# A change to a kernel

A Trainium2 kernel in Tile. Each change is traced through the code before it is run; then its result is given, and at the end why.

## The inputs

From the reference program:

~~~python
D_MODEL = 1024
BATCH = 1
SEQ = 256
DEPTH = 2
N_EVEN = (DEPTH + 1) // 2
N_ODD = DEPTH // 2
EPS = 1e-6
GDN_HEADS = D_MODEL // 256
GDN_DK = 128
GDN_DV = 128
GDN_CONV = 4
GDN_CHUNK = 64
SB_HEADS = D_MODEL // 128
SB_DH = 64
SB_BLOCK = 128
RET_HEADS = D_MODEL // 256
RET_DK = 256
RET_DV = 512
RET_CHUNK = 128
ROPE_BASE = 10000.0
FFN_HIDDEN = ((8 * D_MODEL // 3 + 255) // 256) * 256
GDN_QK = GDN_HEADS * GDN_DK
GDN_VW = GDN_HEADS * GDN_DV
SB_W = SB_HEADS * SB_DH
HYB_SPLITS = (GDN_QK, GDN_QK, GDN_VW, GDN_VW, GDN_HEADS, GDN_HEADS, SB_W, SB_W, SB_W)
HYB_IN = sum(HYB_SPLITS)
CONV_CH = 2 * GDN_QK + GDN_VW
MIX_W = GDN_VW + SB_W
RET_QK = RET_HEADS * RET_DK
RET_VW = RET_HEADS * RET_DV
RET_SPLITS = (RET_QK, RET_QK, RET_VW, RET_VW)
RET_IN = sum(RET_SPLITS)
MIX_WIDTH = D_MODEL
LRU_WIDTH = MIX_WIDTH // 2
LRU_BLOCKS = 8
LRU_BLOCK_DIM = LRU_WIDTH // LRU_BLOCKS
CONV_WIDTH = 4
LRU_C = 8.0
N_HEADS = 8
HEAD_DIM = (MIX_WIDTH - LRU_WIDTH) // N_HEADS
def setup_inputs(seed=0):
    out = dict(first_inputs(seed))
    for name, value in second_inputs(seed + 1).items():
        if name != "x":
            out[name + "_2"] = value
    return out
def setup_inputs(seed=0):
    import zlib
    import numpy as np
    out = dict(_drawn_inputs(seed))
    spreads = {}
    factors = {'sb_q_norm': 4.908,
     'sb_k_norm': 5.047,
     'lru_ba_2': 24.877,
     'lru_bx_2': 8.0,
     'cmp_pos_k_2': 33.556,
     'cmpk_b1_2': 50.342,
     'cmpk_b2_2': 64.0,
     'cmp_pos_v_2': 4.536,
     'cmpv_b1_2': 6.725,
     'cmpv_b2_2': 4.46,
     'gn_lru_g_2': 5.456,
     'gn_nsa_g_2': 5.116}
    for name, (base, spread) in spreads.items():
        noise = np.random.default_rng([zlib.crc32(name.encode()), seed]).standard_normal(out[name].shape)
        drawn = base * np.exp(spread * noise) if base else spread * noise
        out[name] = __import__('jax').numpy.asarray(drawn.astype(out[name].dtype))
    for name, factor in factors.items():
        out[name] = (out[name] * factor).astype(out[name].dtype)
    return out
~~~

## The kernel

This version passes the check below. Parts that the changes do not touch are left out, as marked.

~~~python
import numpy as np
import contextlib
import concourse.bass as bass
import concourse.tile as tile
from concourse import mybir
D, T, HID, NE = 1024, 256, 2816, 22
PAR = []
for _l in range(2):
    PAR += [(f"ada_b{_l}", 48), (f"nm{_l}", 8), (f"nf{_l}", 8)]
PAR += [("hconv", 48), ("sbq", 1), ("sbk", 1)]
for _l in range(2):
    PAR += [(f"bin{_l}", 16), (f"cw{_l}", 16), (f"cb{_l}", 4), (f"ba{_l}", 4), (f"bx{_l}", 4),
            (f"lam{_l}", 4), (f"gl{_l}", 4), (f"gn{_l}", 4), (f"posk{_l}", 32), (f"posv{_l}", 32),
            (f"l1g{_l}", 8), (f"l1b{_l}", 8), (f"l2g{_l}", 8), (f"l2b{_l}", 8),
            (f"kb2{_l}", 1), (f"kw2{_l}", 64), (f"vw2{_l}", 64)]
ROW = [("alog", 4), ("dtb", 4), ("gnorm", 128)]
for _l in range(2):
    ROW += [(f"bvs{_l}", 128), (f"bvw{_l}", 128), (f"bg{_l}", 24), (f"vb2{_l}", 128),
            (f"kb1{_l}", 64), (f"vb1{_l}", 64)]
def _offsets(table):
    out, o = {}, 0
    for n, w in table:
        out[n] = (o, w)
        o += w
    return out, o
PAR_AT, NPAR = _offsets(PAR)
ROW_AT, NROW = _offsets(ROW)
def columns(v):
    return np.asarray(v).reshape(-1, 128).T
def fm_units(w):
    n = w.shape[1] // 128
    return w.reshape(8, 128, n, 128).transpose(2, 1, 0, 3).reshape(n, 128, 1024)
def tm_units(w, cols):
    kc = 1024 // cols
    n = w.shape[1] // cols
    return w.reshape(8 // kc, kc, 128, n, cols).transpose(3, 0, 2, 1, 4).reshape(n * 8 // kc, 128, 1024)
def _nsa_order():
    idx = []
    for c in range(4):
        idx += list(range(64 * c, 64 * c + 64)) + list(range(256 + 64 * c, 256 + 64 * c + 64))
    return np.array(idx)
def constants():
# ... lines 43 to 45 left out
    C = {}
# ... lines 47 to 56 left out
    G = {}
# ... lines 58 to 70 left out
    R = {}
# ... lines 72 to 85 left out
    N = {}
# ... lines 87 to 102 left out
def _const_arrays():
    arrs, at = {}, {}
    for name, parts in constants().items():
        o, cols = {}, 0
        for n, a in parts.items():
            o[n] = (cols, a.shape[1])
            cols += a.shape[1]
        arrs[name] = np.concatenate([np.asarray(a, np.float32) for a in parts.values()], axis=1)
        at[name] = o
    return arrs, at
def pack(I):
    I = {k: np.asarray(v) for k, v in I.items()}
    A, _ = _const_arrays()
# ... lines 116 to 204 left out
AF = mybir.ActivationFunctionType
ALU = mybir.AluOpType
PSUM = bass.MemoryType.PSUM
DRAM = bass.MemoryType.DRAM
ALPHA = 4.0 ** 0.25
GATE_UNIT = 2.0 ** 15
RAWS, BIGS = 3, 2
ALL_STAGES = ("hyb", "ffn0", "ret", "ffn1", "mix0", "peer0", "mix1", "peer1")
def weave(main, *others):
    for _ in main:
        for o in others:
            next(o, None)
    for o in others:
        for _ in o:
            pass
def twice(steps):
    for _ in steps:
        next(steps, None)
        yield
class Body:
    def __init__(self, tc, I, out, stages=ALL_STAGES):
        self.tc, self.nc, self.I, self.out, self.stages = tc, tc.nc, I, out, stages
        self.at = _const_arrays()[1]
    def par(self, name):
        o, w = PAR_AT[name]
        return self.PAR[:, o:o + w]
    def row(self, name):
        o, w = ROW_AT[name]
        return self.ROW[:, o:o + w]
    def con(self, name, t=None, table="k_base"):
        o, w = self.at[table][name]
        return (self.BASE if t is None else t)[:, o:o + w]
    def load_const(self, pool, table, after=None):
        a = self.I[table]
        t = pool.tile([128, a.shape[1]], F32, name=table)
        self.load(t, a, after)
        return t
    def load(self, t, a, after=None):
        if after is None:
            self.nc.scalar.dma_start(t, a)
        else:
            with self.tc.issue_after(after.ins):
                self.nc.sync.dma_start(t, a)
    def ps(self, shape, tag="r", dt=F32):
        return (self.PA if tag == "a" else self.PR).tile(shape, dt, name="ps_" + tag, tag=tag)
    def load2(self, ap, pool=None):
        t = (pool or self.RAW).tile([128, 2, 1024], F32, name="raw", tag="raw")
        self.last_load = self.nc.sync.dma_start(t, ap.rearrange("u p f -> p u f"))
        return t
    def load_pair(self, ap, pool=None, t=None):
        if t is None:
            t = (pool or self.RAW).tile([128, 2, 1024], F32, name="raw", tag="raw")
        self.last_load = self.nc.sync.dma_start(t.rearrange("p u f -> p (u f)"), ap)
        return t
    def split(self, src, n=1024, pool=None, tag="w"):
        hi = self.HL.tile([128, 1024], F32R, name="whi", tag="whi")
        lo = self.HL.tile([128, 1024], F32R, name="wlo", tag="wlo")
        with self.behind("act"):
            self.last_hi = self.nc.scalar.activation(hi[:, :n], src, AF.Copy)
        with self.behind("dve"):
            self.last_split = self.nc.vector.tensor_sub(lo[:, :n], src, hi[:, :n].bitcast(F32))
        return hi, lo
    def behind(self, engine):
        n, ins = self.fence[engine]
        self.fence[engine] = (n - 1, ins)
        return self.tc.issue_after(ins) if 0 <= n < self.FENCED else contextlib.nullcontext()
    def units(self, ap, n):
        for i in range(0, n, 2):
            t = self.load2(ap[i:i + 2])
            for j in range(2):
                yield self.split(t[:, j, :])
    def fm_product(self, out, unit):
        nc = self.nc
        whi, wlo = unit
        for k in range(8):
            a, b = whi[:, k * 128:(k + 1) * 128], wlo[:, k * 128:(k + 1) * 128]
            nc.tensor.matmul(out, a, self.hhi[:, k, :], start=(k == 0), stop=False)
            nc.tensor.matmul(out, a, self.hlo[:, k, :], start=False, stop=False)
            nc.tensor.matmul(out, b, self.hhi[:, k, :], start=False, stop=(k == 7))
# ... lines 284 to 296 left out
    def narrow(self, W, w, n):
        nc = self.nc
        hi = W.tile([128, 8 * n], F32R, name="nhi", bufs=1)
        lo = W.tile([128, 8 * n], F32R, name="nlo", bufs=1)
# ... lines 301 to 308 left out
        t = W.tile([n, 256], F32, name="narrow")
# ... lines 310 to 314 left out
        yield out
    def out_product(self, outs, unit, ahi, alo, first, last, tis=(0, 1), halves=(0, 1)):
        nc = self.nc
        whi, wlo = unit
        for ti in tis:
            xh, xl = ahi[:, ti * 128:(ti + 1) * 128], alo[:, ti * 128:(ti + 1) * 128]
            for half in halves:
                s = slice(half * 512, half * 512 + 512)
                nc.tensor.matmul(outs[ti][half], xh, whi[:, s], start=first, stop=False)
                nc.tensor.matmul(outs[ti][half], xh, wlo[:, s], start=False, stop=False)
            for half in halves:
                s = slice(half * 512, half * 512 + 512)
                nc.tensor.matmul(outs[ti][half], xl, whi[:, s], start=False, stop=last)
    def out_tail(self, acc, tail):
        for ti in range(2):
            for half in range(2):
                for i, (unit, ahi, alo) in enumerate(tail):
                    self.out_product(acc, unit, ahi, alo, False, i == len(tail) - 1, tis=(ti,), halves=(half,))
    def acc4(self):
        return [[self.ps([128, 512], "a") for _ in range(2)] for _ in range(2)]
    def rsqrt(self, pool, src, n, scale, eps, name):
        nc = self.nc
        r = pool.tile([128, n], F32, name=name)
        nc.vector.tensor_scalar(r, src, scale, eps, op0=ALU.mult, op1=ALU.add)
        nc.gpsimd.tensor_tensor(r, r, self.con("mhalf")[:, 0:1].to_broadcast([128, n]), op=ALU.pow)
        return r
    def rsqrt2(self, pool, halves, eps, name):
        nc = self.nc
        r = pool.tile([128, 1], F32, name=name)
        nc.vector.tensor_scalar(r, halves[:, 0:1], halves[:, 1:2], eps, op0=ALU.add, op1=ALU.add)
        nc.gpsimd.tensor_tensor(r, r, self.con("mhalf"), op=ALU.pow)
        return r
    def to_fm(self, src, nk, hi, lo, scale=None, bias=None, first=0, diag=None, fence=True, full=None):
        nc = self.nc
        p4 = {}
        for k in range(0, nk, 2):
# ... lines 351 to 359 left out
            pv = p4[k].rearrange("p a b c -> p a (b c)")
            d = slice(first + k, first + k + 2)
            if scale is None:
                act = nc.scalar.activation(hi[:, d, :], pv, AF.Copy)
                dve = nc.vector.tensor_sub(lo[:, d, :], pv, hi[:, d, :].bitcast(F32))
            else:
                f = self.WK.tile([128, 2, 256], F32, name="fmf", tag="fmf") if full is None else full[:, d, :]
# ... lines 367 to 374 left out
    def new_m(self):
        m = self.HT.tile([128, 2, 8, 256], F32R, name="mm", tag="hh")
        self.mhi, self.mlo = m[:, 0], m[:, 1]
    def new_h(self):
        self.hh = self.HT.tile([128, 2, 8, 256], F32R, name="hh", tag="hh")
        self.hhi, self.hlo = self.hh[:, 0], self.hh[:, 1]
    def x_to_h(self, full=None):
        self.new_h()
        if self.pending is None:
            self.to_fm(lambda ti, k: self.X[:, ti, k * 128:(k + 1) * 128], 8, self.hhi, self.hlo)
        else:
            z, g, b, diag, _ = self.pending
            self.to_fm(lambda ti, k: z[:, ti, k * 128:(k + 1) * 128], 8, self.hhi, self.hlo, scale=g, bias=b, diag=diag,
                       full=full)
    def x_norm(self, acc=None, gt=None, norm=True):
        nc = self.nc
        P = self.WK
        self.rms = []
        for ti in range(2):
            ss = P.tile([128, 2], F32, name="nss", tag="nss")
            for half in range(2):
                s = slice(half * 512, half * 512 + 512)
                x = self.X[:, ti, s]
                t = P.tile([128, 512], F32, name="gres", tag="gres")
# ... lines 399 to 403 left out
            if norm:
                r = self.rsqrt2(P, ss, 1e-6, "nrs")
                d = P.tile([128, 128], F32, name="nrd", tag=f"nrd{ti}", bufs=1)
                nc.vector.tensor_scalar(d, self.ident, r[:, 0:1], None, op0=ALU.mult)
                self.rms.append(d)
    def mod_norm(self, gain, sc, sh):
        nc = self.nc
        g = self.WK.tile([128, 8], F32, name="gsc", tag="gsc")
        for k in range(0, 8, 2):
            nc.vector.scalar_tensor_tensor(g[:, k:k + 2], sc[:, k:k + 2], 1.0, gain[:, k:k + 2], op0=ALU.add, op1=ALU.mult)
        if not self.rms:
            self.x_norm()
        self.new_h()
        self.to_fm(lambda ti, k: self.X[:, ti, k * 128:(k + 1) * 128], 8, self.hhi, self.hlo, scale=g, bias=sh,
                   diag=self.rms)
        self.rms = []
    def ada_steps(self, l, groups, paired=False, pool=None):
        nc = self.nc
        mod = self.mod.setdefault(l, {})
        for i in groups:
            mod[i] = self.MOD.tile([128, 8], F32, name=f"mod{l}_{i}")
        order = [(i, c) for c in range(0, 8, 2) for i in groups] if paired else [(i, c) for i in groups for c in range(0, 8, 2)]
        for i, c in order:
            m, j = mod[i], i * 8 + c
            t2 = self.load2(self.I["ada"][l, j:j + 2]) if pool is None else None
            for q in range(2):
                if pool is None:
                    t = t2[:, q, :]
                else:
                    t = pool.tile([128, 1024], F32, name="adr", bufs=3)
# ... lines 434 to 438 left out
    def gate_row(self, l, i):
        nc = self.nc
        t = self.GT.tile([128, 1024], F32, name="gt", tag="gt")
        for half in range(2):
            p = self.ps([128, 4, 128])
            for k in range(4):
                c = half * 4 + k
                nc.tensor.matmul(p[:, k, :], self.mod[l][i][:, c:c + 1].to_broadcast([128, 128]), self.ident,
                                 start=True, stop=True)
            nc.scalar.activation(t[:, half * 512:half * 512 + 512], p.rearrange("p a b -> p (a b)"), AF.Copy)
        return t
    def out_all(self, acc, ap, hi, lo, n, first=0):
        U = {}
        order = [(first + i) % n for i in range(n)]
        for i, c in enumerate(order):
            if c not in U:
# ... lines 455 to 462 left out
    def hyb(self):
        nc, tc, I = self.nc, self.tc, self.I
        m = self.mod[0]
        self.mod_norm(self.par("nm0"), m[1], m[0])
        with tc.tile_pool(name="hy", bufs=1) as P, tc.tile_pool(name="hw", bufs=2) as W:
            K = P.tile([128, I["k_hyb"].shape[1]], F32, name="k_hyb")
            con = lambda n: self.con(n, K, "k_hyb")
            one = self.con("one")
            ab = P.tile([128, 64], F32, name="hab")
            kq = P.tile([128, 4, 2, 256], F32, name="kq")
            cvT = P.tile([128, 4, 256], F32, name="cvT")
            sqk = P.tile([128, 2, 4, 256], F32, name="sqk")
            sv = P.tile([128, 2, 512], F32, name="sv")
            sg = P.tile([128, 2, 512], F32, name="sg")
            qbd = P.tile([128, 4, 2, 256], F32, name="qbd")
            hc = P.tile([128, 48], F32, name="hch")
            nc.vector.tensor_scalar(hc, self.par("hconv"), 0.5, None, op0=ALU.mult)
            U = self.units(I["hyb_fm"], 20)
            def conv(p, ch, dst):
                xb = W.tile([128, 260], F32, name="xb")
                nc.vector.memset(xb[:, 0:4], 0.0)
                nc.scalar.activation(xb[:, 4:260], p, AF.Copy)
                w = hc[:, ch * 4:ch * 4 + 4]
                acc = W.tile([128, 256], F32, name="cacc")
                nc.scalar.activation(acc, xb[:, 1:257], AF.Copy, scale=w[:, 0:1])
                for j in range(1, 4):
                    nc.vector.scalar_tensor_tensor(acc, xb[:, 1 + j:257 + j], w[:, j:j + 1], acc,
                                                   op0=ALU.mult, op1=ALU.add)
                nc.scalar.activation(xb[:, 4:260], acc, AF.Tanh)
                nc.vector.scalar_tensor_tensor(dst, xb[:, 4:260], 1.0, acc, op0=ALU.add, op1=ALU.mult)
            def squares(ss, src, cols, n):
                s = W.tile([128, 256], F32, name="sqr")
                nc.scalar.activation(s, src, AF.Square)
                def sums():
                    for ti in range(2):
                        nc.tensor.matmul(ss[:, ti, cols:cols + n], s[:, ti * 128:(ti + 1) * 128],
                                         one if n == 1 else self.con("ind2"), start=True, stop=True)
                return sums
# ... lines 501 to 524 left out
            shi = P.tile([128, 4, 256], F32R, name="shi")
            slo = P.tile([128, 4, 256], F32R, name="slo")
            gn2 = P.tile([128, 128], F32, name="gn2")
            nc.vector.tensor_scalar(gn2, self.row("gnorm"), 0.5, None, op0=ALU.mult)
            def others():
# ... lines 530 to 539 left out
                V = self.units(I["hyb_tm"], 8)
# ... lines 541 to 551 left out
                gq8 = P.tile([128, 1], F32, name="gq8")
                nc.vector.tensor_scalar(gq8, self.par("sbq"), 0.125, None, op0=ALU.mult)
                nc.gpsimd.memset(qbd, 0.0)
                for i in range(8):
                    rx = W.tile([128, 2, 2, 64], F32, name="rsx")
# ... lines 557 to 590 left out
            O, vb0 = [], []
            weave(self.gdn(P, W, con, gates, norms, kq, cvT, ready, O, vb0), others(), self.ada_steps(0, (2, 4, 3)))
            gt = self.gate_row(0, 2)
            self.new_m()
# ... lines 595 to 598 left out
            lo = [mlo[:, c, :] for c in range(4)] + [slo[:, c, :] for c in range(4)]
            self.out_all(acc, I["hyb_out"], hi, lo, 8, first=4)
            self.x_norm(acc, gt)
    def gdn_gates(self, P, pab):
        nc = self.nc
        xx = P.tile([128, 2, 4], F32, name="gx")
        nc.vector.tensor_add(xx, pab[:, :, 0:4], self.row("dtb")[:, None, :].to_broadcast([128, 2, 4]))
        ax = P.tile([128, 2, 4], F32, name="gax")
        nc.scalar.activation(ax, xx, AF.Abs)
        nc.scalar.activation(ax, ax, AF.Exp, scale=-1.0)
        ea = P.tile([128, 4], F32, name="gea")
        nc.scalar.activation(ea, self.row("alog"), AF.Exp)
        beta = P.tile([128, 2, 4], F32, name="gbeta")
# ... lines 612 to 616 left out
        g = P.tile([128, 2, 4], F32, name="gg")
# ... lines 618 to 623 left out
        gc = P.tile([128, 2, 2, 4], F32, name="gc")
        nc.vector.tensor_copy(gc.rearrange("p a b c -> p a (b c)"), p)
        gcum, gtot = gc[:, 0], gc[:, 1]
        egc = P.tile([128, 2, 4], F32, name="egc")
        nc.scalar.activation(egc, gcum, AF.Exp)
        kd = P.tile([128, 4], F32, name="kdc")
# ... lines 630 to 632 left out
    def gdn_norms(self, P, ss):
        nc = self.nc
        r1 = self.rsqrt(P, ss.rearrange("p a b -> p (a b)"), 16, 1.0, 1e-6, "gr1").rearrange("p (a b) -> p a b", a=2)
        rk2 = P.tile([128, 2, 4], F32, name="gr2")
        nc.vector.tensor_mul(rk2, r1[:, :, 0:4], r1[:, :, 0:4])
        nc.vector.tensor_scalar(r1[:, :, 4:8], r1[:, :, 4:8], 128.0 ** -0.5, None, op0=ALU.mult)
        return r1, rk2
    def gdn(self, P, W, con, gates, norms, kq, cvT, ready, O, vb0):
# ... lines 641 to 644 left out
        br2 = P.tile([128, 2, 4], F32, name="gbr2")
        nc.vector.tensor_mul(br2, beta, rk2)
        bv = P.tile([128, 2, 4], F32, name="gbv")
        nc.vector.tensor_mul(bv, beta, r1[:, :, 0:4])
        bg = P.tile([128, 4], F32, name="gbg")
        nc.vector.tensor_mul(bg, egc[:, 1], br2[:, 1])
        D, LT, AT, X, XT, vb = [], [], [], [], [], []
        for n in range(2):
# ... lines 653 to 656 left out
            Dc = P.tile([128, 4, 128], F32, name=f"Dc{n}")
            Ds = P.tile([128, 4, 128], F32, name=f"Ds{n}")
# ... lines 659 to 679 left out
            x = P.tile([128, 4, 128], F32, name=f"X{n}")
            xt = P.tile([128, 4, 128], F32, name=f"XT{n}")
# ... lines 682 to 691 left out
        for n in range(2):
# ... lines 693 to 695 left out
            k = P.tile([128, 4, 128], F32, name=f"ktok{n}")
# ... lines 697 to 701 left out
        for lev in range(1, 7):
# ... lines 703 to 705 left out
            for n in range(2):
# ... lines 707 to 709 left out
                z = W.tile([128, 4, 64], F32, name=f"Z{n}")
# ... lines 711 to 722 left out
        for n in range(2):
            t = slice(n * 128, n * 128 + 128)
            v = P.tile([128, 4, 128], F32, name=f"vb{n}")
# ... lines 726 to 731 left out
        U = []
# ... lines 733 to 740 left out
        o = P.tile([128, 2, 4, 128], F32, name="go")
# ... lines 742 to 772 left out
    def gdn_out(self, P, o, r1, sq, sg, mhi, mlo):
        nc = self.nc
        so = P.tile([128, 2, 4], F32, name="goss")
# ... lines 776 to 790 left out
    def stick(self, P, W, con, sqk, qbd, sv, mhi, mlo):
        nc = self.nc
        for b in range(2):
            z = P.tile([128, 2, 768], F32, name="sbz")
            e = P.tile([128, 2, 768], F32, name="sbe")
# ... lines 796 to 842 left out
    def ffn(self, l, ada=()):
        nc, I = self.nc, self.I
        m = self.mod[l]
        self.mod_norm(self.par(f"nf{l}"), m[4], m[3])
        with self.tc.tile_pool(name="ff", bufs=2) as W:
            self.ffn_loop(l, self.ada_list(ada, W), W)
    def ada_list(self, ada, pool):
        for l, groups in ada:
            yield from self.ada_steps(l, groups, pool=pool)
    def ffn_loop(self, l, extra, W):
        nc, I = self.nc, self.I
# ... lines 854 to 857 left out
        for j in range(23):
            if j < 22:
# ... lines 860 to 865 left out
                a = W.tile([128, 256], F32, name="fa")
                nc.scalar.activation(a, p[:, 0, :], AF.Silu)
                nc.vector.tensor_mul(a, a, p[:, 1, :])
                ahi = W.tile([128, 256], F32R, name="fah", bufs=3)
                alo = W.tile([128, 256], F32R, name="fal", bufs=3)
# ... lines 871 to 887 left out
    def ret(self, ada=()):
        nc, tc, I = self.nc, self.tc, self.I
        m = self.mod[1]
        self.mod_norm(self.par("nm1"), m[1], m[0])
        with tc.tile_pool(name="re", bufs=1) as P, tc.tile_pool(name="rw", bufs=2) as W:
            K = self.load_const(P, "k_ret")
# ... lines 894 to 896 left out
            U = self.units(I["ret_fm"], 16)
            V = self.units(I["ret_tm"], 32)
            PT = P.tile([128, 4, 384], F32, name="rPT")
            extra = self.ada_list(ada, W)
            for h in range(4):
                qk = []
                for z in range(2):
# ... lines 904 to 906 left out
                    tc_ = W.tile([128, 2, 256], F32, name="rtc", bufs=1)
                    ts_ = W.tile([128, 2, 256], F32, name="rts", bufs=1)
                    nc.vector.tensor_mul(tc_, p, cosb)
                    nc.vector.tensor_mul(ts_, p, sinb)
                    r = W.tile([128, 2, 256], F32, name=f"rq{z}")
# ... lines 912 to 923 left out
            o = P.tile([128, 2, 4, 512], F32, name="ro")
            ss = P.tile([128, 2, 4], F32, name="rss")
            for h in range(4):
# ... lines 927 to 929 left out
                v = W.tile([128, 2, 512], F32, name="rv")
# ... lines 931 to 939 left out
                for ti in range(2):
                    next(extra, None)
                    d = W.tile([128, 512], F32, name="rdump", tag="rsil")
# ... lines 943 to 945 left out
            ohi = P.tile([128, 16, 256], F32R, name="rohi")
            olo = P.tile([128, 16, 256], F32R, name="rolo")
            for h in range(4):
# ... lines 949 to 951 left out
                for ti in range(2):
                    s = W.tile([128, 512], F32, name="rsil", tag="rsil")
                    nc.scalar.activation(s, outs[ti], AF.Silu)
                    nc.vector.scalar_tensor_tensor(o[:, ti, h, :], o[:, ti, h, :], r[:, ti * 4 + h:ti * 4 + h + 1], s,
                                                   op0=ALU.mult, op1=ALU.mult)
                self.to_fm(lambda ti, k, h=h: o[:, ti, h, k * 128:(k + 1) * 128], 4, ohi, olo, first=4 * h, fence=False)
            for _ in extra:
                pass
# ... lines 960 to 963 left out
    def mix(self, l):
        nc, tc, I = self.nc, self.tc, self.I
        self.x_to_h()
        par = lambda n: self.par(f"{n}{l}")
        with tc.tile_pool(name="mx", bufs=1) as P, tc.tile_pool(name="mw", bufs=2) as W:
            K = self.load_const(P, "k_nsa")
            con = lambda n: self.con(n, K, "k_nsa")
            U = self.units(I["sec_fm"][l], 16)
            bias = par("bin")
            w1 = P.tile([128, 2, 2048], F32, name="cw1", tag="cw1")
# ... lines 974 to 976 left out
            bd = P.tile([128, 4, 2, 128], F32, name="lbd")
            nc.sync.dma_start(bd.rearrange("p a b c -> p (a b c)"), I["sec_bd"][l])
            gw = P.tile([128, 192], F32, name="sgw")
            nc.sync.dma_start(gw, I["sec_g"][l])
            kbd = P.tile([128, 2, 2, 256], F32, name="kbd")
            nc.gpsimd.memset(kbd, 0.0)
            kv = P.tile([128, 2, 256], F32, name="skv", tag="skv")
# ... lines 984 to 994 left out
            q = P.tile([128, 4, 256], F32, name="snq")
            for i in range(4):
# ... lines 997 to 999 left out
                if i == 0:
                    pg = next(pg)
                    gts = P.tile([128, 2, 24], F32, name="sgts")
# ... lines 1003 to 1007 left out
            distr = P.tile([128, 2, 448], F32R, name="distr")
            slope = P.tile([128, 4, 128], F32R, name="slope")
# ... lines 1010 to 1018 left out
            vs = P.tile([128, 2, 256], F32, name="svs")
            o0 = ROW_AT[f"bvs{l}"][0]
            for ti in range(2):
                nc.vector.tensor_add(vs[:, ti, :], outs[ti], self.ROW[:, o0:o0 + 256])
            self.settle()
            yf = P.tile([128, 8, 256], F32, name="yf")
            weave(self.nsa(P, W, q, kbd, vs, kcb, vcb, gts, distr, slope, yf),
# ... lines 1026 to 1029 left out
            zz = P.tile([128, 2, 2048], F32, name="mz", tag="cw1")
            z = zz[:, 0, :].rearrange("p (a b) -> p a b", a=2)
            zs = P.tile([128, 2, 2], F32, name="mzs")
            for part in (0, 1):
                for i in range(4 * part, 4 * part + 4):
                    s = W.tile([128, 256], F32, name="ysq", tag="lr")
# ... lines 1036 to 1061 left out
    def layer_norm(self, z, zs, l, which, ti, half):
        nc, P = self.nc, self.WK
        if ti == half == 0:
            zn = self.BIG.tile([128, 2, 1024], F32, name="zn", tag="big")
# ... lines 1066 to 1073 left out
        d = P.tile([128, 128], F32, name="nrd", tag=f"nrd{ti}", bufs=1)
# ... lines 1075 to 1077 left out
    def ln_stats(self, z, zs, ti, half, dump):
        nc, P = self.nc, self.WK
        s = slice(half * 512, half * 512 + 512)
        if half == 0:
            self.lnm = P.tile([128, 4], F32, name="lnm", tag="lnm")
            self.lnv = P.tile([128, 2], F32, name="lnv", tag="lnv")
# ... lines 1084 to 1092 left out
        r = P.tile([128, 1], F32, name="lnr", tag="lnr")
# ... lines 1094 to 1097 left out
    def ln_rows(self, l, which):
        G = self.BIG.tile([128, 2, 1024], F32, name="lngb", tag="big")
        for i in range(2):
            self.load(G[:, i, :], self.I["lnrow"][l, 2 * which + i:2 * which + i + 1, :].to_broadcast([128, 1024]),
                      self.last_load)
        return G
    def finish(self, z, zs, l, which, ti, half):
# ... lines 1105 to 1112 left out
        G = self.last_rows
        y = self.BIG.tile([128, 2, 1024], F32, name="zn", tag="big")
# ... lines 1115 to 1122 left out
    def settle(self):
        if self.pending is None:
            return
        nc = self.nc
        z, rs = self.pending[0], self.pending[4]
        l, which = self.pend_rows
        G = self.ln_rows(l, which)
        with self.tc.issue_after(self.last_split.ins):
            for ti in range(2):
                nc.vector.scalar_tensor_tensor(self.X[:, ti, :], z[:, ti, :], rs[ti], G[:, 0, :], op0=ALU.mult, op1=ALU.mult)
                nc.vector.tensor_add(self.X[:, ti, :], self.X[:, ti, :], G[:, 1, :])
        self.pending = None
    def compress(self, l, P, W, kv, w1):
        nc = self.nc
        par = lambda n: self.par(f"{n}{l}")
        kcb = P.tile([128, 2, 32], F32, name="kcb")
        vcb = P.tile([64, 128], F32, name="vcb")
        nc.gpsimd.memset(kcb, 0.0)
        nc.gpsimd.memset(vcb, 0.0)
        for z, (pos, b1, w2) in enumerate((("posk", "kb1", "kw2"), ("posv", "vb1", "vw2"))):
            kp = W.tile([128, 32, 30], F32, name="kpos", bufs=1)
# ... lines 1144 to 1152 left out
            hid = W.tile([32, 64], F32, name="chid")
            nc.vector.tensor_add(hid[0:30, :], p[0:30, :], self.row(f"{b1}{l}")[0:30, :])
            x, y = hid[0:30, :], W.tile([32, 64], F32, name="chy")[0:30, :]
# ... lines 1156 to 1162 left out
            hT = W.tile([64, 32], F32, name="chT")
# ... lines 1164 to 1176 left out
    def lru_columns(self, l):
        nc = self.nc
        lam = self.par(f"lam{l}")
        s4 = self.S4[:, l]
        ab = s4[:, 1]
        nc.scalar.activation(ab, lam, AF.Abs)
        nc.scalar.activation(ab, ab, AF.Exp, scale=-1.0)
        nc.scalar.activation(ab, ab, AF.Ln, bias=self.con("one"))
        nc.vector.tensor_scalar(s4[:, 0], lam, -1.0, 0.0, op0=ALU.mult, op1=ALU.max)
        nc.vector.tensor_add(s4[:, 0], s4[:, 0], ab)
        nc.vector.tensor_scalar(s4[:, 0], s4[:, 0], 4.0, None, op0=ALU.mult)
        nc.vector.tensor_scalar(s4[:, 1], s4[:, 0], -1.0, None, op0=ALU.mult)
    def lru(self, l, P, W, U, bias, bd, yf):
# ... lines 1190 to 1192 left out
        bh = P.tile([128, 2, 4], F32, name="lbh")
        nc.vector.tensor_scalar(bh[:, 0], par("ba"), 0.5, None, op0=ALU.mult)
        nc.vector.tensor_scalar(bh[:, 1], par("bx"), 0.5, None, op0=ALU.mult)
        xb = P.tile([128, 4, 260], F32, name="lxb")
        nc.gpsimd.memset(xb[:, :, 0:4], 0.0)
        xc = P.tile([128, 4, 256], F32, name="lxc")
        u = P.tile([128, 4, 256], F32, name="lu")
        a = P.tile([128, 4, 256], F32, name="la")
        th = P.tile([128, 4, 256], F32, name="lth")
# ... lines 1202 to 1212 left out
        gg = P.tile([128, 4, 256], F32, name="lgg")
# ... lines 1214 to 1232 left out
    def lru_gates(self, W, bd, bh, s4, i, xc, u, a, th):
        nc = self.nc
        p = self.ps([128, 2, 256], "a")
        for z in range(2):
            nc.tensor.matmul(p[:, z, :], bd[:, i, z, :], xc[:, i, :], start=True, stop=True)
        r = W.tile([128, 256], F32, name="lr", tag="lr")
        nc.scalar.activation(r, p[:, 0, :], AF.Tanh, bias=bh[:, 0, i:i + 1], scale=0.5)
        nc.scalar.activation(u[:, i, :], p[:, 1, :], AF.Tanh, bias=bh[:, 1, i:i + 1], scale=0.5)
        nc.scalar.activation(a[:, i, :], r, AF.Exp, bias=s4[:, 1, i:i + 1], scale=s4[:, 1, i:i + 1])
        nc.scalar.activation(th[:, i, :], r, AF.Tanh, bias=s4[:, 0, i:i + 1], scale=s4[:, 0, i:i + 1])
    def nsa(self, P, W, q, kbd, vs, kcb, vcb, gts, distr, slope, yf):
        nc = self.nc
        AX = mybir.AxisListType.X
# ... lines 1246 to 1252 left out
        sc = P.tile([128, 16, 32], F32, name="nsc", tag="skv")
        pcv = pc.rearrange("p i (g n) -> p (i g) n", g=2)
        mc = P.tile([128, 2, 16], F32, name="nmc")
# ... lines 1256 to 1264 left out
        cT = P.tile([64, 8, 128], F32, name="ncT")
        def weights(c, ti):
            nk, d0 = 128 * (ti + 1), 128 * ti
            qs = q[:, c, ti * 128:(ti + 1) * 128]
            s = W.tile([128, 2, 2, 256], F32, name="ns")
            mx = W.tile([128, 2, 2], F32, name="nmx")
            sm = W.tile([128, 2, 2], F32, name="nsm")
# ... lines 1272 to 1285 left out
        def values(c, ti, po, s):
# ... lines 1287 to 1289 left out
            for g in range(2):
# ... lines 1291 to 1294 left out
                t = W.tile([128, 4, 128], F32, name=f"nsT{g}")
# ... lines 1296 to 1325 left out
    FEW = ((64, 64), (32, 32))
    DENSE = T - 96
    SPLIT = 48
    FIRST = 10
    UNIT = 2.2
    RANK = 1.35
    TOP = 1.3
    DEC = 5.0
    QUAD = 2.2
    def peer(self, l):
        nc, tc, I = self.nc, self.tc, self.I
        N, FEW = self.DENSE, self.FEW
        with tc.tile_pool(name="pz", bufs=1) as Z:
            self.few_pool = Z
            hk = Z.tile([128, 4, N], F16, name="hk")
            hf = Z.tile([128, 8, 256], F32, name="hf")
            groups = []
            for g, (n, first) in enumerate(FEW):
                few = Z.tile([128, n], U32, name=f"fidx{g}")
                fg = Z.tile([128, n], F32, name=f"fgate{g}")
                fs = Z.tile([128, n], F32, name=f"fs{g}")
                fx = Z.tile([128, 1024], F32, name=f"fx{g}", tag=f"fx{g}")
                pair = Z.tile([128, n], F32, name=f"fpair{g}")
                if n == 64:
                    nc.vector.tensor_add(pair, self.ident[:, 0:64], self.ident[:, 64:128])
                else:
                    nc.vector.tensor_reduce(pair, self.ident.rearrange("p (r n) -> p n r", n=n), axis=mybir.AxisListType.X,
                                            op=ALU.add)
                groups.append((n, first, few, fg, fs, fx, pair))
            sums = {}
            self.x_to_h(hf)
            with tc.tile_pool(name="pt", bufs=1) as P, tc.tile_pool(name="pm0", bufs=1) as M:
                prod = [M.tile([128, self.SPLIT, N], F32, name="prod0")]
                def u_products(w):
                    p = self.ps([128, N])
                    for k in range(8):
                        nc.tensor.matmul(p, w[:, k * 128:(k + 1) * 128], hf[:, k, 0:N], start=(k == 0), stop=(k == 7))
                    return p
                with tc.tile_pool(name="uf", bufs=self.FIRST // 2) as UF:
                    early = []
                    def ahead(i):
                        if i % 2 == 0 and 4 <= i < 4 + self.FIRST:
                            early.append(self.load_pair(I["pu"][l, (i - 4) // 2], UF))
                    with tc.tile_pool(name="hlw", bufs=2) as self.HL, tc.tile_pool(name="psw", bufs=2) as W:
                        best, rest = self.scores(l, P, W, ahead, prod[0].rearrange("p b t -> p (b t)")[:, -2048:])
                        for b in range(self.FIRST):
                            nc.scalar.activation(prod[0][:, b, :], u_products(early[b // 2][:, b % 2, :]), AF.Gelu_apprx_tanh)
                with tc.tile_pool(name="pm", bufs=1) as M:
                    prod.append(M.tile([128, 128 - self.SPLIT, N], F32, name="prod1"))
                    self.peer_units(l, P, M, groups, sums, hk, u_products, best, rest, prod)
            with tc.tile_pool(name="pe", bufs=1) as W:
                self.peer_end(l, W, groups, sums)
    def peer_units(self, l, P, M, groups, sums, hk, u_products, best, rest, prod):
        nc, tc, I = self.nc, self.tc, self.I
        N, SPLIT = self.DENSE, self.SPLIT
        at = lambda b: prod[b >= SPLIT][:, b - SPLIT * (b >= SPLIT), :]
        ru = self.HT.tile([128, 2, 2, 1024], F32, name="ru", tag="hh")
        big = [self.BIG.tile([128, 2, 1024], F32, name="frow", tag="big") for _ in range(2)]
        one = M.tile([128, 1, 1024], F32, name="frow1")
# ... lines 1385 to 1387 left out
        def u_load(b, alone):
            k = b // 2
            if k not in pairs:
                if alone and used[0] % 5 < 3:
                    pairs[k] = self.load_pair(I["pu"][l, k])
                else:
                    pairs[k] = self.load_pair(I["pu"][l, k], t=ru[:, used[1] % 2])
                    used[1] += 1
                used[0] += 1
            return pairs[k][:, b % 2, :]
        def u_unit(alone=True):
            b = state["made"]
            p = u_products(u_load(b, alone))
            t = state["built"]
            if t:
                g = M.tile([128, N], F32, name="gelu", bufs=2)
                nc.scalar.activation(g[:, 0:t], p[:, 0:t], AF.Gelu_apprx_tanh)
                self.gated = nc.vector.tensor_mul(at(b)[:, 0:t], at(b)[:, 0:t], g[:, 0:t])
            if t < N:
                nc.scalar.activation(at(b)[:, t:N], p[:, t:N], AF.Gelu_apprx_tanh)
            state["made"] += 1
        def few_tokens():
            order = [(z, g, j) for z in range(2) for g in range(len(groups)) for j in range(groups[g][0])]
            def fetch(i):
                z, g, j = order[i]
                r = ring[i % len(ring)]
                nc.gpsimd.indirect_dma_start(out=r, out_offset=None, in_=I["pv" if z else "pur"],
                                             in_offset=bass.IndirectOffsetOnAxis(groups[g][2][:, j:j + 1], 0),
                                             element_offset=l * 16384 * 1024)
                return r
            wait = [fetch(i) for i in range(len(ring))]
            for i, (z, g, j) in enumerate(order):
                n, first, few, fg, fs, fx, pair = groups[g]
                r = wait.pop(0)
                with tc.issue_after(self.mark):
                    if z == 0:
                        nc.vector.scalar_tensor_tensor(r, r, 1.0, fx, op0=ALU.mult, op1=ALU.mult, accum_out=fs[:, j:j + 1])
                    elif j == 0:
                        fa = sums[g] = self.few_pool.tile([128, 1024], F32, name=f"fa{g}", tag=f"fx{g}")
                        nc.vector.tensor_scalar(fa, r, fs[:, 0:1], None, op0=ALU.mult)
                    else:
                        fa = sums[g]
                        nc.vector.scalar_tensor_tensor(fa, r, fs[:, j:j + 1], fa, op0=ALU.mult, op1=ALU.add)
                if z == 0 and j % 16 == 15:
                    s = fs[:, j - 15:j + 1]
                    nc.scalar.activation(s, s, AF.Gelu_apprx_tanh)
                    nc.vector.tensor_mul(s, s, fg[:, j - 15:j + 1])
                if i + len(ring) < len(order):
                    wait.append(fetch(i + len(ring)))
                yield
        others = few_tokens()
        spare = [0.0]
        def pace(us):
            spare[0] += us
            while spare[0] > 0 and state["made"] < 128:
                spare[0] -= self.UNIT
                u_unit()
        def both(us):
            next(others)
            pace(us)
        iota4 = P.tile([128, 128, 4], F16, name="iota4")
        with tc.tile_pool(name="ptw", bufs=2) as W:
            self.ranks = W.tile([128, 16, 16, 8], BF16, name="ranks", bufs=1)
            with tc.issue_after(self.last_hi.ins):
                nc.scalar.activation(self.ranks.rearrange("p i a b -> p i (a b)"),
                                     self.con("iota")[:, 0:16, None].to_broadcast([128, 16, 128]), AF.Copy)
                nc.scalar.activation(iota4, self.con("iota")[:, :, None].to_broadcast([128, 128, 4]), AF.Copy)
            out = self.topk(W, W, best, 1, lambda us: pace(us / 4))
            half = W.tile([128, 128], U32, name="fhalf", bufs=1)
            row = W.tile([128, 128], F32, name="frows", bufs=1)
            nc.vector.tensor_copy(half, out[:, 1, :])
            nc.vector.tensor_scalar(half, half, 1, None, op0=ALU.logical_shift_right)
            nc.vector.scalar_tensor_tensor(row, half, 254.0, out[:, 1, :], op0=ALU.mult, op1=ALU.add)
            for n, first, few, fg, fs, fx, pair in groups:
                t = slice(first, first + n)
                for r in range(128 // n):
                    s, c = slice(r * n, r * n + n), slice(r * n, r * n + n)
                    nc.vector.scalar_tensor_tensor(few[s, :], out[t, 0, c], 2.0, row[t, c], op0=ALU.mult, op1=ALU.add)
                    nc.scalar.activation(fg[s, :], out[t, 2, c], AF.Copy)
            self.turn(W, out, hk, 1, N - 128)
            self.settle()
            for n, first, few, fg, fs, fx, pair in groups:
                for s in range(0, 128, n):
                    nc.scalar.activation(fx[s:s + n, :], self.X[first:first + n, 1, :], AF.Copy)
            pace(5.0)
            for r in rest:
                self.top16(W, *r, 128)
                pace(self.RANK)
            def several(us):
                if us == self.DEC:
                    for _ in range(4):
                        next(others)
                        us += 1.25
                pace(us)
            out = self.topk(W, W, best, 0, several)
            self.turn(W, out, hk, 0, 128)
        with tc.tile_pool(name="gw", bufs=2) as W:
            self.gbuild(W, iota4, hk, prod, state, both)
        left = 128 - state["made"]
        done, acc = 0, [self.ps([128, 2, N], "a") for _ in range(4)]
        todo = 2 * sum(n for n, *_ in groups)
        taken = [2 * 0]
        last = []
        def v_part(v, b, cs):
            for c in cs:
                nc.tensor.matmul(acc[c // 2][:, c % 2, :], v[:, c * 128:(c + 1) * 128], at(b),
                                 start=(b == 0 and c % 2 == 0), stop=(b == 127), skip_group_check=True)
        for b in range(128):
# ... lines 1496 to 1503 left out
            else:
                last.append((rv[:, b % 2, :], b))
            next(others, None)
            if b % self.MORE == 0:
                next(others, None)
        for _ in others:
            pass
        self.dense_acc = acc
# ... lines 1512 to 1514 left out
    MORE = 6
    def peer_end(self, l, W, groups, sums):
        nc, N, acc = self.nc, self.DENSE, self.dense_acc
        back = W.tile([128, 8, N], F32, name="pback")
# ... lines 1519 to 1528 left out
        for half in range(2):
            s = slice(half * 512, half * 512 + 512)
            for g, (n, first, few, fg, fs, fx, pair) in enumerate(groups):
                nc.tensor.matmul(outs[1][half][first:first + n, :], pair, sums[g][:, s], start=True, stop=True)
            for c in range(4):
                nc.tensor.transpose(outs[1][half][0:N - 128, c * 128:(c + 1) * 128], back[:, 4 * half + c, 128:N], self.ident)
        z = W.tile([128, 2, 1024], F32, name="pz_")
        zs = W.tile([128, 2, 2], F32, name="pzs")
# ... lines 1537 to 1542 left out
    def scores(self, l, P, W, ahead, lent):
        nc, I = self.nc, self.I
        sk = W.tile([128, 256], F32, name="subk", bufs=1)
        nc.sync.dma_start(sk, I["subk"][l])
        U = self.units(I["wq"][l], 16)
        best = [(P.tile([128, 8, 2, 16], F32, name=f"tm{ti}"), P.tile([128, 8, 2, 16], U32, name=f"tix{ti}"))
                for ti in range(2)]
        def keys(i, qt):
            p2 = self.ps([128, 2, 128], "a")
            for ti in range(2):
                nc.tensor.matmul(p2[:, ti, :], qt[:, ti * 128:(ti + 1) * 128], sk[:, (i % 2) * 128:(i % 2) * 128 + 128],
                                 start=True, stop=True)
            for ti in range(2):
                s = W.tile([128, 128], F32, name="psc", bufs=8) if ti else lent[:, i * 128:i * 128 + 128]
                nc.scalar.activation(s, p2[:, ti, :], AF.Copy)
                ranked[ti].append((s, *(a[:, i // 2, i % 2, :] for a in best[ti])))
        ranked = [[], []]
        late = None
        for i in range(16):
            p = self.ps([128, 256])
            self.fm_product(p, next(U))
            ahead(i)
            qt = W.tile([128, 256], F32, name="pq")
            nc.scalar.activation(qt, p, AF.Copy)
            if late is not None:
                keys(*late)
            late = (i, qt)
            while len(ranked[1]) > 2:
                self.top16(W, *ranked[1].pop(0), 128)
        keys(*late)
        for r in ranked[1]:
            self.top16(W, *r, 128)
        return best, ranked[0]
    def top16(self, W, src, m, ix, n):
        nc = self.nc
        t = W.tile([128, 128], F32, name="tk")
        nc.vector.max(m[:, 0:8], src)
        nc.vector.max_index(ix[:, 0:8], m[:, 0:8], src)
        nc.vector.match_replace(t[:, :n], m[:, 0:8], src, -3.0e38)
        nc.vector.max(m[:, 8:16], t[:, :n])
        self.mark = nc.vector.max_index(ix[:, 8:16], m[:, 8:16], t[:, :n]).ins
    def topk(self, P, W, best, ti, pace):
        nc = self.nc
        m, ix = best[ti]
        ixb = W.tile([128, 2, 16, 8], BF16, name="tixb", bufs=1)
        nc.vector.tensor_copy(ixb, ix.rearrange("p h c k -> p c k h"))
        cand = P.tile([128, 8, 80], F32, name="cand", bufs=1)
        for at, i, ni, nj in ((0, 0, 1, 16), (16, 1, 7, 8), (72, 8, 8, 1)):
# ... lines 1591 to 1593 left out
        cv = W.tile([128, 16, 8], F32, name="tcv", bufs=1)
        ci = W.tile([128, 16, 8], U32, name="tci", bufs=1)
        for h in range(8):
            self.top16(W, cand[:, h, :], cv[:, :, h], ci[:, :, h], 80)
            pace(self.TOP)
        out = W.tile([128, 3, 128], F32, name="tout", bufs=1)
        e = out[:, 2, :].rearrange("p (k h) -> p k h", h=8)
        nc.vector.tensor_tensor(e, cv, cv[:, 0:1, :].to_broadcast([128, 16, 8]), op=ALU.subtract)
        cif = ci.rearrange("p a b -> p (a b)")
        iu = W.tile([128, 128], U32, name="tiu", bufs=1)
        fi, fs = (W.tile([128, 128], F32, name=n, bufs=1) for n in ("tfi", "tfs"))
        fb = W.tile([128, 2, 16, 8], BF16, name="tfb", bufs=1)
# ... lines 1606 to 1608 left out
        nc.vector.tensor_copy(fb[:, 0].rearrange("p a b -> p (a b)"), fi)
        nc.vector.tensor_scalar(fs, fi, 8.0, 8.0, op0=ALU.mult, op1=ALU.add)
        nc.vector.scalar_tensor_tensor(fs, fi, 16.0, fs, op0=ALU.mult, op1=ALU.min)
        nc.vector.scalar_tensor_tensor(fs, fi, 64.0, fs, op0=ALU.add, op1=ALU.min)
        nc.vector.tensor_tensor(fb[:, 1].rearrange("p a b -> p (a b)"), cif, fs, op=ALU.subtract)
        for z in range(2):
            eq = W.tile([128, 16, 16, 8], BF16, name="teq", bufs=1)
# ... lines 1616 to 1619 left out
            nc.vector.tensor_tensor(out[:, z, :], eq[:, 0].rearrange("p a b -> p (a b)"),
                                    eq[:, 1].rearrange("p a b -> p (a b)"), op=ALU.add)
            pace(self.DEC)
        nc.scalar.activation(e, e, AF.Exp)
        sm = W.tile([128, 8], F32, name="tsm")
# ... lines 1625 to 1628 left out
    def turn(self, W, out, hk, ti, n):
        nc = self.nc
        p = self.ps([128, 3, 128], "a")
        for z in range(3):
            nc.tensor.transpose(p[:, z, :], out[:, z, :], self.ident)
        t = slice(ti * 128, ti * 128 + n)
        nc.scalar.activation(hk[:, 0:2, t], p[:, 0:2, 0:n], AF.Copy)
        nc.scalar.activation(hk[:, 2, t], p[:, 2, 0:n], AF.Copy, scale=GATE_UNIT)
        nc.vector.scalar_tensor_tensor(hk[:, 3, t], p[:, 2, 0:n], GATE_UNIT, hk[:, 2, t], op0=ALU.mult, op1=ALU.subtract)
    def gbuild(self, W, iota4, hk, prod, state, pace):
        nc, SPLIT = self.nc, self.SPLIT
        late = None
        for quad in range(self.DENSE // 4):
            t = slice(quad * 4, quad * 4 + 4)
            AB = W.tile([128, 2, 128, 4], F16, name="gAB")
            B2 = W.tile([128, 2, 128, 4], F16, name="gB2")
# ... lines 1645 to 1648 left out
            if late is not None:
                late()
            pace(self.QUAD)
            def late(AB=AB, B2=B2, t=t):
                p = self.ps([128, 4, 128], "a")
# ... lines 1654 to 1667 left out
    FENCE = 2
    FENCED = 1
    def run(self):
        nc, tc, I = self.nc, self.tc, self.I
        S = self.stages
        self.pending, self.rms = None, []
        self.fence = {"act": (-1, None), "dve": (-1, None)}
        with tc.tile_pool(name="cp", bufs=1) as CP, \
                tc.tile_pool(name="ht", bufs=1) as self.HT, \
                tc.tile_pool(name="pa_", bufs=4, space=PSUM) as self.PA, \
                tc.tile_pool(name="pr_", bufs=4, space=PSUM) as self.PR:
            self.X = CP.tile([128, 2, 1024], F32, name="X")
            self.PAR = CP.tile([128, NPAR], F32, name="par")
            self.BASE = CP.tile([128, I["k_base"].shape[1]], F32, name="k_base")
            self.ident = self.con("ident")
            self.ROW = CP.tile([128, NROW], F32, name="row")
            self.S4 = CP.tile([128, 2, 2, 4], F32, name="s4")
            first = [n for n in S if n in ("hyb", "ffn0", "ret", "ffn1")]
            if first:
                with tc.tile_pool(name="raw", bufs=3) as self.RAW, tc.tile_pool(name="hl", bufs=3) as self.HL, \
                        tc.tile_pool(name="mod", bufs=1) as self.MOD, tc.tile_pool(name="gtp", bufs=1) as self.GT, \
                        tc.tile_pool(name="wk", bufs=2) as self.WK:
                    self.crow = self.MOD.tile([128, 1024], F32, name="crow")
# ... lines 1691 to 1693 left out
                    self.mod = {}
                    first = self.ada_steps(0, (1, 0) if "hyb" in S else range(6), paired="hyb" in S)
                    next(first)
                    next(first)
                    at = self.last_load
                    self.load(self.X, I["x"].rearrange("(a p) d -> p a d", p=128), at)
                    self.load(self.BASE, I["k_base"], at)
                    if "hyb" in S:
                        self.x_norm()
                    for _ in first:
                        pass
                    if "hyb" in S:
# ... lines 1706 to 1729 left out
            with tc.tile_pool(name="raw2", bufs=RAWS) as self.RAW, tc.tile_pool(name="wk2", bufs=2) as self.WK, \
                    tc.tile_pool(name="big", bufs=BIGS) as self.BIG:
                for l in range(2):
                    if f"mix{l}" in S:
                        with tc.tile_pool(name="hl", bufs=3) as self.HL:
                            self.mix(l)
                    if f"peer{l}" in S:
                        self.peer(l)
                self.settle()
            if "peer1" not in S:
                for ti in range(2):
                    nc.sync.dma_start(self.out[0, ti * 128:ti * 128 + 128, :], self.X[:, ti, :])
    def start_loads(self):
        nc, I = self.nc, self.I
        nc.scalar.dma_start(self.BASE, I["k_base"])
        nc.scalar.dma_start(self.X, I["x"].rearrange("(a p) d -> p a d", p=128))
        nc.scalar.dma_start(self.PAR, I["par"])
        nc.scalar.dma_start(self.ROW, I["row"].to_broadcast([128, NROW]))
def kernel(**inputs):
    import concourse.bacc as bacc
    from concourse.bass_utils import run_bass_kernel_spmd
    arrays = {f"in_{k}_dram": v for k, v in pack(inputs).items()}
    nc = bacc.Bacc("TRN2", target_bir_lowering=False, num_devices=1)
    I = {k[3:-5]: nc.dram_tensor(k, v.shape, mybir.dt.from_np(v.dtype), kind="ExternalInput").ap()
         for k, v in arrays.items()}
    out = nc.dram_tensor("out_0_dram", (1, 256, 1024), F32, kind="ExternalOutput").ap()
    with tile.TileContext(nc) as tc:
        Body(tc, I, out).run()
    r = run_bass_kernel_spmd(nc, [arrays], core_ids=[0])
    return r.results[0]["out_0_dram"]
~~~

## The check

Each version is built for the chip and then run in the instruction-level simulator with its race detector on. The run must end, and the outputs must be finite and agree with the reference within bounds. A version can fail by a data race, a semaphore race, a deadlock, NaN or inf, wrong values, a read of memory that it has not written, or a refusal by the build. The simulator fills memory that was never written with NaN and refuses most reads of bytes that still belong to an earlier tile. Tile gives a tile its slot at its first write; tiles of one tag take their slots in the order in which the code first writes them, while other ready work may be reordered; a deadlock over slots is found when the kernel is built. The race detector takes semaphore waits and drains, with what follows from them, as order. Queue order serves between TensorE's matmuls and transposes, except in the row-tile case below; on another engine it does not order a compute instruction's write after an earlier compute instruction's read, whatever the distance. It also counts as data races, when nothing orders them, two engines on one PSUM bank and 32-partition quadrant, reads included; two matmuls from different row tiles of one tiling mode into one bank and quadrant; and two Pool instructions in which different Q7 cores both read or both write the same 16 partitions, the cores being counted from each operand's start partition. A wait on an engine's compute instruction covers its earlier compute instructions. Most reads of SBUF or PSUM bytes last written under another tensor's name are refused, padding included.

## Change 1, to the kernel above

~~~diff
--- before.py
+++ after.py
@@ -1416,6 +1416,7 @@
                                              element_offset=l * 16384 * 1024)
                 return r
             wait = [fetch(i) for i in range(len(ring))]
+            yield
             for i, (z, g, j) in enumerate(order):
                 n, first, few, fg, fs, fx, pair = groups[g]
                 r = wait.pop(0)
@@ -1464,6 +1465,7 @@
                     s, c = slice(r * n, r * n + n), slice(r * n, r * n + n)
                     nc.vector.scalar_tensor_tensor(few[s, :], out[t, 0, c], 2.0, row[t, c], op0=ALU.mult, op1=ALU.add)
                     nc.scalar.activation(fg[s, :], out[t, 2, c], AF.Copy)
+            next(others)
             self.turn(W, out, hk, 1, N - 128)
             self.settle()
             for n, first, few, fg, fs, fx, pair in groups:
~~~

### Trace

1. Hunk one adds a bare `yield` in `few_tokens`, between `wait = [fetch(i) for i in range(len(ring))]` and the item loop. The first `next` therefore issues only the opening gathers into `ring`. Hunk two adds `next(others)` in `peer_units`, after the loop that writes `few` and `fg` and before `self.turn(W, out, hk, 1, N - 128)` and `self.settle()`. Touched: the `ring` tiles (`frow`, tag "big", and `frow1`), `few`, and the order of first writes under tag "big". No PSUM tile, shape or index changes.

2. Does the item count stay aligned? The order has 2*(64+32) = 192 items. The added `next` stops at the added `yield`. The next one, inside `several` at the first `us == self.DEC`, handles i = 0, z = 0, g = 0, j = 0, just as the old first `next` did. A middle trip, i = 96, is z = 1, j = 0 as before. The last, i = 191, is still reached by `next(others, None)` in the loop `for b in range(128)`. The numbering is unchanged.

3. Do the early gathers read written indices? For n = 64 the loop has r = 0, 1 and writes `few[0:64]` and `few[64:128]`. For n = 32, r = 0..3 covers all 128 partitions. Both groups are complete before the added call, and Tile orders the Pool gather after those Vector writes. This closes. The operands are the same `nc.gpsimd.indirect_dma_start` as before, so legality does not change.

4. Is `fx` read too soon? The item body reads `fx`, but the added call ends before any item. `fx` is written after `self.settle()`, and the first item comes later still. The added `yield` closes this.

5. Which slots do the early gathers need? `big = [self.BIG.tile([128, 2, 1024], F32, name="frow", tag="big") for _ in range(2)]` makes two tiles in a pool with `bufs=BIGS`, which is 2. They take slots at first write, not at this line. `ring` itself is set in left-out lines of `peer_units`; `big` and `one` have no other printed use, and `r` is a row of 1024 as their rows are.

6. What else wants tag "big" nearby? `settle` calls `ln_rows`, which runs `G = self.BIG.tile([128, 2, 1024], F32, name="lngb", tag="big")` and loads it. Might `settle` return early here? `peer` runs `self.x_to_h(hf)`, and only the branch with `self.pending` set passes `full=full`. `u_products` reads `hf`, so pending must be set in the passing code. Nothing printed clears it before this `settle`, so G is allocated and written.

7. Order before the change: G is written in `settle` and read for X. Its slot and that of the pending `zn` then become free, and the two `frow` tiles are written at the first `next(others)` in `several`.

8. Order after the change: frow A, frow B, then G. `layer_norm` allocates `zn` under the same tag; that it is `self.pending[0]` is set in left-out lines. If so, `zn` holds one slot until the reads of `z` in `settle`, frow A takes the other, and frow B waits for `zn`. Those reads come in `scalar_tensor_tensor(self.X[...], z[...], rs[ti], G[:, 0, :], ...)`, which needs G, and G is first written after frow B.

9. Does the cycle depend on where `z` lives? Suppose both slots are free. frow A and frow B take them, and G needs one back. The frow tiles are last read by items of `few_tokens`, whose z = 0 form reads `fx`. `fx` is a copy of `self.X[first:first + n, 1, :]`, which `settle` writes from G. G waits for a frow release, the release waits for items, and the items wait for `fx`, X and G. Reordering other ready work cannot break this, because first writes within one tag keep code order.

10. Remaining place: the Pool queue, but the cycle already stands without that. `turn` uses a PA tile and `hk`, neither touched by the gathers.

11. Weighing: indices, count and `fx` order all close. The tag "big" cycle is present on every schedule and rests on the unseen `ring` line only for the ring holding the `big` tiles. The forecast is a slot deadlock, found while the kernel is built, in the first `peer` call.

Verdict before the run: it deadlocks (chance of passing: 4 in 100).

### Result

The version deadlocked.

~~~text
DeadlockException: Deadlock detected!
Tile frow_10144 (needed by I-10301, InstDMACopy from kernel.py::1414) is waiting for a slot of tag 'big' of pool 'big' (bufs=2); all of that tag's slots are held by frow_10143, zn_9208.
Tile raw_14895 (needed by I-14896, InstDMACopy from kernel.py::252) is waiting for a slot of tag 'raw' (without tag= or offset=, a tile's tag is its name) of pool 'raw2' (bufs=3); all of that tag's slots are held by raw_14667, raw_14729, raw_14825.
If the tiles on a line above must be live at the same time, raise bufs= for their tag or give some of them another tag.
  line 1758, in kernel: with tile.TileContext(nc) as tc:
~~~

## Trying a fix

Step 8 found it: frow_10144, for I-10301 at line 1414, is frow B; frow_10143 is frow A and zn_9208 the pending `z`, filling bufs=2 of 'big'. The second line's raw_14895 wait is likely a consequence. The gathers must follow `settle`, so the added call moves there.

~~~diff
--- before.py
+++ after.py
@@ -1466,7 +1466,7 @@
                     nc.vector.scalar_tensor_tensor(few[s, :], out[t, 0, c], 2.0, row[t, c], op0=ALU.mult, op1=ALU.add)
                     nc.scalar.activation(fg[s, :], out[t, 2, c], AF.Copy)
-            next(others)
             self.turn(W, out, hk, 1, N - 128)
             self.settle()
+            next(others)
             for n, first, few, fg, fs, fx, pair in groups:
                 for s in range(0, 128, n):
~~~

G is now first written before both `frow` tiles, as in the passing kernel. The reads in `settle` release `zn` and G without needing any gather, so both slots come free. The opening gathers still precede the `fx` copies, `pace(5.0)` and the second `topk`, and the bare `yield` keeps the 192 items aligned. Space is unchanged. The remaining risk is a wait on the Pool queue or an order in left-out lines; it looks small. Chance of passing: 93 in 100.

The patched version passed the check.

The pass confirms that moving `next(others)` behind `self.settle()` removes the slot cycle; the patched version was not run on a chip. It cures the fault and gives up issuing the gathers ahead of `turn` and `settle`, though they stay ahead of the `fx` copies. "The gathers must follow `settle`" is too strong: a tag of its own for `lngb` in `ln_rows` would also break the cycle, if space allows; no run tried it.

## Why change 1 failed

Tiles of one tag are first written in the order in which the code writes them; the check's text gives this rule. Under tag "big" the failing version puts both frow writes ahead of `G`, while the reads that free the pending tile also take `G`. In the kernel before the change, `settle` stood ahead of the first `next(others)`, so the pending tile and `G` could be released before the frows needed their slots.

On a chip. The build stops while the instructions are being ordered, so no program exists and nothing reaches a chip.

The trace in hindsight. The forecast of a slot deadlock was right, and step 8 decided it. Its conditional on `self.pending[0]` rested on left-out lines, as did the content of `ring` in step 5; the holders and the waiting gather in the message bear both out. Step 9's case of two free slots was posed only as a supposition and is not what happened. Step 6's argument that pending is set fits the live `zn`. The trace did not foresee the "raw" line. In the patched version that line is gone too, with nothing changed but the place of the call, which fits its being a consequence.

To carry over. When a call that first writes tiles of a tag is moved ahead of another user of that tag, list the tag's holders and check that each can be released without a tile of that same tag whose first write now comes later in code order.
